# A change to a kernel

A Trainium2 kernel in Tile. Each change is traced through the code before it is run; then its result is given, and at the end why.

## The inputs

From the reference program:

~~~python
D_MODEL = 1024
BATCH = 1
SEQ = 256
DEPTH = 1
SB_HEADS = 8
SB_HEAD_DIM = 64
SB_WIDTH = SB_HEADS * SB_HEAD_DIM
SB_BLOCK = 128
GLA_HEADS = 4
GLA_DK = 64
GLA_DV = 128
GLA_KW = GLA_HEADS * GLA_DK
GLA_VW = GLA_HEADS * GLA_DV
GLA_RANK = 16
GLA_TAU = 16.0
GLA_CHUNK = 64
D_FF = 2816
CONV_WIDTH = 3
EPS = 1e-6
IN_SIZES = (SB_WIDTH, SB_WIDTH, SB_WIDTH,
            GLA_KW, GLA_KW, GLA_VW, GLA_VW,
            GLA_RANK,
            D_MODEL, D_MODEL)
IN_TOTAL = sum(IN_SIZES)
D_POOL = D_MODEL // 2
POOL_WINDOWS = (2, 4, 8, 16)
N_POOL_GROUPS = len(POOL_WINDOWS)
POOL_GROUP_DIM = D_POOL // N_POOL_GROUPS
V_HEAD_DIM = 64
N_HEADS = (D_MODEL // 2) // V_HEAD_DIM
D_ATTN = N_HEADS * V_HEAD_DIM
D_MIX = D_POOL + D_ATTN
QK_NOPE_DIM = 64
QK_ROPE_DIM = 32
QK_DIM = QK_NOPE_DIM + QK_ROPE_DIM
Q_LORA_RANK = D_MODEL // 4
KV_LORA_RANK = D_MODEL // 8
ROPE_THETA = 10000.0
Q_BLOCK = 128
D_IN_PROJ = D_POOL + Q_LORA_RANK + KV_LORA_RANK + QK_ROPE_DIM
N_EXPERTS = 32
def setup_inputs(seed=0):
    out = dict(first_inputs(seed))
    for name, value in second_inputs(seed + 1).items():
        if name != "x":
            out[name + "_2"] = value
    return out
def setup_inputs(seed=0):
    import zlib
    import numpy as np
    out = dict(_drawn_inputs(seed))
    spreads = {}
    factors = {'b_gate': 2.955, 'conv_b': 3.005, 'b_gate_up_2': 8.0, 'b_down_2': 8.0, 'b_router_2': 3.091}
    for name, (base, spread) in spreads.items():
        noise = np.random.default_rng([zlib.crc32(name.encode()), seed]).standard_normal(out[name].shape)
        drawn = base * np.exp(spread * noise) if base else spread * noise
        out[name] = __import__('jax').numpy.asarray(drawn.astype(out[name].dtype))
    for name, factor in factors.items():
        out[name] = (out[name] * factor).astype(out[name].dtype)
    return out
~~~

## The kernel

This version passes the check below. Parts that the changes do not touch are left out, as marked.

~~~python
from contextlib import ExitStack
import numpy as np
import concourse.bass as bass
import concourse.tile as tile
from concourse import mybir
F32 = mybir.dt.float32
F32R = mybir.dt.float32r
BF16 = mybir.dt.bfloat16
I32 = mybir.dt.int32
U32 = mybir.dt.uint32
AF = mybir.ActivationFunctionType
OP = mybir.AluOpType
AX = mybir.AxisListType
PSUM = bass.MemoryType.PSUM
PE = mybir.EngineType.PE
P = 128
T = 256
D = 1024
DC = 8
NF = 22
NE = 32
CAP = 64
EPS = 1e-6
NEG = -1.0e30
RING_A = 3
RING_B = 2
RING_C = 5
RING = RING_A + RING_B + RING_C
QSCALE = 96.0 ** -0.5
ALPHA = 1.702
LIMIT = 7.0
VEC = {}
# ... lines 33 to 38 left out
NVEC = _n
CST = {}
# ... lines 41 to 45 left out
NCST = _n
# ... lines 47 to 52 left out
TWO_PI = 6.283185307179586
MAGIC = 12582912.0
PI_LO = 3.1415925
TWO_PI_PARTS = (6.28125, 0.0019350051879882812, 3.0199159795074593e-07)
W_IN_ORDER = (("gqk", 1536), ("gv", 2048), ("sbq", 0), ("sbk", 512), ("sbv", 1024), ("gr", 2560),
# ... lines 58 to 61 left out
    def put(name, v):
        a, b = CST[name]
        c[:, a:b] = v
    put("suf", np.where(i[:, None] >= i[None, :], -1.0, 0.0))
    same = (i[:, None] // 64) == (i[None, :] // 64)
# ... lines 67 to 141 left out
def build(nc, tc, a, out, dump=lambda name, ap: None, upto=99):
    ctx = ExitStack()
    mm = nc.tensor.matmul
    act = nc.scalar.activation
    vtt = nc.vector.tensor_tensor
    vts = nc.vector.tensor_scalar
    stt = nc.vector.scalar_tensor_tensor
    with ctx:
        enter = ctx.enter_context
        enter(tc.manual_schedule(engines={PE, mybir.EngineType.SP}))
        cp = enter(tc.tile_pool(name="cp", bufs=1))
        ring = [enter(tc.tile_pool(name="ra", bufs=RING_A))] * RING_A
        aux = enter(tc.tile_pool(name="aux", bufs=4, space=PSUM))
        front = ExitStack()
        fenter = front.enter_context
        mmp = fenter(tc.tile_pool(name="mm", bufs=4, space=PSUM))
        hl = fenter(tc.tile_pool(name="hl", side="right", bufs=3))
        fc = fenter(tc.tile_pool(name="fc", side="right", bufs=1))
        rs = fenter(tc.tile_pool(name="rs", side="right", bufs=1))
        phase = ExitStack()
        ctx.push(phase)
        def table(name, after=None):
            phase.close()
            with tc.issue_after(after.ins) if after else ExitStack():
                pre = tc.keep_in_program_order(nc.scalar.preload_act_table_set(name))
            phase.enter_context(tc.issue_after(pre.ins if hasattr(pre, "ins") else pre))
        LNEXP = "natural_log_exp_and_others"
        table(LNEXP)
        def load(pool, name, shape, ap, dt=F32, eng=None):
            t = pool.tile(shape, dt, name=name)
            (eng or nc.sync).dma_start(out=t, in_=ap)
            return t
        def ring_tile():
            ring.append(ring.pop(0))
            return ring[-1].tile([P, 4096], F32, name="w")
        def wload(ap, n=4096):
            t = ring_tile()
            nc.sync.dma_start(out=t[:, :n], in_=ap)
            return t
        def eload(i):
            t = ring_tile()
            cuts = (0, 4096) if i < 6 * NE - 4 else (0, 2048, 4096) if i < 6 * NE - 1 else (0, 2048, 3072, 4096)
            for p, q in zip(cuts, cuts[1:]):
                nc.sync.dma_start(out=t[:, p:q], in_=a["wexp"][i // 6, i % 6, :, p:q])
            return t
        def bank(pool, name):
            return pool.tile([P, 512], F32, name=name)
        xs = ExitStack()
        xp = xs.enter_context(tc.tile_pool(name="xp", side="right", bufs=1))
        xT = xp.tile([P, DC, T], F32, name="xT")
# ... lines 192 to 200 left out
        def vec(name, j=0, n=1):
            s = VEC[name][0]
            return vecs[:, s + j:s + j + n]
        def const(name):
            s, e = CST[name]
            return cst[:, s:e]
        def const2(name):
            s, e = CS2[name]
            return cst2[:, s:e]
        ident = const2("ident")
        ones = cp.tile([P, P], F32, name="ones")
        nc.vector.memset(ones, 1.0)
        nones = fc.tile([P, P], F32, name="nones")
        nc.vector.memset(nones, -1.0)
        def rstd(ps, n, name, y=None):
            u = rs.tile([P, T], F32, name="rs_u")
            l = rs.tile([P, T], F32, name="rs_l")
            if y is None:
                y = rs.tile([P, T], F32, name=name)
# ... lines 220 to 227 left out
        def split(src, n, name="", pool=None):
            shape = [P, n]
            hi = (pool or hl).tile(shape, F32R, name=name + "hi")
            lo = (pool or hl).tile(shape, F32R, name=name + "lo")
            act(hi, src, AF.Copy)
            vtt(lo, src, hi[:].bitcast(F32), op=OP.subtract)
            return hi, lo
        def split3(src, k, n):
            hi = hl.tile([P, 1024], F32R, name="hi")
            lo = hl.tile([P, 1024], F32R, name="lo")
            hv = hi[:].rearrange("p (k n) -> p k n", k=k)
            lv = lo[:].rearrange("p (k n) -> p k n", k=k)
            act(hv, src, AF.Copy)
            vtt(lv, src, hv.bitcast(F32), op=OP.subtract)
            return hv, lv
        def unit_b(ps, hv, lv, xh, xl, nk, start=True, stop=True):
            for k in range(nk):
                mm(ps, hv[:, k, :], xh[:, k, :], start=start and k == 0, stop=False, skip_group_check=True)
                mm(ps, hv[:, k, :], xl[:, k, :], start=False, stop=False, skip_group_check=True)
            for k in range(nk):
                mm(ps, lv[:, k, :], xh[:, k, :], start=False, stop=stop and k == nk - 1, skip_group_check=True)
# ... lines 249 to 279 left out
        def run(gen):
            for _ in gen:
                pass
        def fill(gens, n):
            for _ in range(n):
                while gens:
                    try:
                        next(gens[0])
                        break
                    except StopIteration:
                        gens.pop(0)
        def colsum(sq, nk, ps, start=True, stop=True):
            for k in range(nk):
                mm(ps, ones, sq[:, k, :], start=start and k == 0, stop=stop and k == nk - 1, skip_group_check=True)
        sq = xp.tile([P, DC, T], F32, name="sq")
        xh = xp.tile([P, DC, T], F32R, name="xh")
        xl = xp.tile([P, DC, T], F32R, name="xl")
# ... lines 297 to 304 left out
        ap1 = ats.enter_context(tc.tile_pool(name="ap1", side="right", bufs=1))
        tp = ats.enter_context(tc.tile_pool(name="tp", side="right", bufs=2))
# ... lines 307 to 309 left out
        def s2():
            return ap1.tile([P, 512], F32, name="s2", bufs=3)
        wt = {}
        for j, (name, _) in enumerate(W_IN_ORDER):
            wt[name] = (lambda j=j: wload(a["win"][j].rearrange("p k n -> p (k n)")))
        gqk = ap1.tile([P, 4, T], F32, name="gqk")
        gq, gk = gqk[:, 0:2, :], gqk[:, 2:4, :]
        vv = ap1.tile([P, 4, 512], F32, name="vv")
        gv, sbv = vv[:, 0:2, :], vv[:, 2:4, :]
        qk = ap1.tile([P, 8, T], F32, name="qk")
        sbq, sbk = qk[:, 0:4, :], qk[:, 4:8, :]
        gr = ap1.tile([P, 4, T], F32, name="gr")
        gates = ap1.tile([P, 16, T], F32, name="gates")
        r0 = rs.tile([P, T], F32, name="r0")
        rcol = fc.tile([P, 2], F32, name="rcol")
        r0b = r0[:].unsqueeze(1).to_broadcast([P, 2, T])
        def ev_cols(dst, scale=None):
            def f(j, ps):
                o, i = dst[:, 2 * j:2 * j + 2, :], ps[:].rearrange("p (a t) -> p a t", a=2)
                if scale is None:
                    vtt(o, i, r0b, op=OP.mult)
                else:
                    stt(o, i, scale, r0b, op0=OP.mult, op1=OP.mult)
            return f
        def ev_gqk(j, ps):
            ev_cols((gq, gk)[j], (0.125, None)[j])(0, ps)
        def ev_rows(dst):
            def f(tt, ps):
                act(dst[:, tt, :], ps, AF.Copy, scale=rcol[:, tt:tt + 1])
            return f
        def later(f):
            yield from f()
# ... lines 342 to 349 left out
        wgs = tuple(ap1.tile([P, DC, 16], F32R, name=n) for n in ("wgh", "wgl"))
# ... lines 351 to 354 left out
        gaT = ap1.tile([16, T], F32, name="gaT")
        vtt(gaT, gaps[:16, :T], r0[0:16, :], op=OP.mult)
        rps = bank(aux, "aux")
        for tt in range(2):
# ... lines 359 to 373 left out
        for tt in range(2):
# ... lines 375 to 378 left out
        ls = ap1.tile([P, 2, 256], F32, name="ls")
        act(t1, aps, AF.Abs)
        act(t1, t1, AF.Exp, scale=-1.0)
# ... lines 382 to 390 left out
        cums = ap1.tile([P, 2, 4, 64], F32, name="ls")
# ... lines 392 to 394 left out
        qdki = ap1.tile([P, 4, T], F32, name="qdki")
        qd, ki = qdki[:, 0:2, :], qdki[:, 2:4, :]
        ke = ap1.tile([P, 2, T], F32, name="ke")
        fl = lambda t: (t if isinstance(t, bass.AP) else t[:]).rearrange("p k t -> p (k t)")
        dec = ap1.tile([P, 2, 4], F32, name="dec")
        act(e1, cumf, AF.Exp)
        vtt(fl(qd), fl(gq), e1, op=OP.mult)
        e2 = s2()
        act(e2, cumf, AF.Exp, scale=-1.0)
        vtt(fl(ki), fl(gk), e2, op=OP.mult)
# ... lines 405 to 409 left out
        vtt(fl(ke), fl(gk), e3, op=OP.mult)
        fill(fillers, 2)
        gm = ap1.tile([P, 1, 128], I32, name="gm")
        nc.vector.tensor_copy(gm[:, 0, :], const("glamask"))
        attT = ap1.tile([P, 2, 4, 128], F32, name="attT")
        nc.gpsimd.memset(attT, 0.0)
        kps = bank(aux, "aux")
        for tt in range(2):
# ... lines 418 to 428 left out
        ket = ap1.tile([P, 2, 2, 128], F32, name="ls")
# ... lines 430 to 445 left out
        S = ap1.tile([P, 3, 2, 128], F32, name="S")
# ... lines 447 to 452 left out
        og = [bank(aux, "aux") for _ in range(2)]
# ... lines 454 to 465 left out
        og_s = ap1.tile([P, 2, 2, T], F32, name="gqk")
        gsq = ap1.tile([P, 2, 512], F32, name="attT")
# ... lines 468 to 475 left out
        gl = ap1.tile([P, 2, 512], F32, name="qdki")
# ... lines 477 to 479 left out
        act(gl, gl, AF.Exp, scale=-0.5)
        vtt(gl[:].rearrange("p a b -> p (a b)"), gl[:].rearrange("p a b -> p (a b)"),
            og_s[:].rearrange("p a b t -> p (a b t)"), op=OP.mult)
        bmask = ap1.tile([P, 128], BF16, name="bmask")
        nc.vector.tensor_copy(bmask, const("sbmask"))
        bid = fc.tile([P, 128], BF16, name="bid")
        nc.vector.tensor_copy(bid, ident)
        sh = ap1.tile([P, 4, T], F32R, name="sh")
        sl = ap1.tile([P, 4, T], F32R, name="sl")
        fill(fillers, 5)
        def sb_z(h):
# ... lines 491 to 498 left out
            l = tp.tile([P, 512], F32, name="t1")[:, :384]
            sp = tp.tile([P, 512], F32, name="t2")[:, :384]
# ... lines 501 to 505 left out
        def sb_c(z, sp):
            suf = const("suf")
            mm(z[:, 0:256], suf, sp[:, 0:256], start=False, stop=False, skip_group_check=True)
            mm(z[:, 128:256], nones, sp[:, 256:384], start=False, stop=False, skip_group_check=True)
            mm(z[:, 256:384], suf, sp[:, 256:384], start=False, stop=True, skip_group_check=True)
            w = tp.tile([P, 512], F32, name="t3")[:, :384]
            act(w, z[:, :384], AF.Exp)
            return w
        def sb_o(h, w, ops):
            o = ops[(h % 2) * 64:(h % 2) * 64 + 64, 0:256]
            mm(o, sbv[:, 0, h * 64:(h + 1) * 64], w[:, 0:256], start=True, stop=False, skip_group_check=True)
            mm(o[:, 128:256], sbv[:, 1, h * 64:(h + 1) * 64], w[:, 256:384], start=False, stop=True,
               skip_group_check=True)
        def sb():
            for p in range(4):
                zz = [sb_z(2 * p + i) for i in range(2)]
                yield
                ww = [sb_c(*v) for v in zz]
                yield
                o = bank(mmp, "mm")
                for i in range(2):
                    sb_o(2 * p + i, ww[i], o)
                act(sh[:, p, :], o[:, :T], AF.Copy)
                vtt(sl[:, p, :], o[:, :T], sh[:, p, :].bitcast(F32), op=OP.subtract)
                yield
# ... lines 531 to 535 left out
        for i, _ in enumerate(sb()):
# ... lines 537 to 541 left out
        posi = ap1.tile([P, T], I32, name="posi")
        nc.gpsimd.dma_start(out=posi, in_=a["pos"].to_broadcast([P, T]))
        rope = const("rope")
        cs = fc.tile([P, T], F32, name="cs")
# ... lines 546 to 560 left out
        bg2 = fc.tile([P, 16], F32, name="bg2")
        vts(bg2, vec("b_gate", 0, 16), 0.5, None, op0=OP.mult)
        ghl = xp.tile([P, DC, T], F32R, name="sq")
# ... lines 564 to 576 left out
        yh = ap1.tile([P, DC, T], F32R, name="vv")
        yl = ap1.tile([P, DC, T], F32R, name="qk")
        wv = [w[:].rearrange("p (k n) -> p k n", k=4) for w in wb]
        for c2 in range(4):
# ... lines 581 to 588 left out
            ya = tp.tile([P, 512], F32, name="t1")
            yb = tp.tile([P, 512], F32, name="t2")
# ... lines 591 to 597 left out
        fh = xp.tile([P, DC, T], F32R, name="xh")
        flo = xp.tile([P, DC, T], F32R, name="xl")
        fg = xp.tile([P, DC, T], F32, name="sq")
# ... lines 601 to 603 left out
        def ev_out(t0):
            def f(j, ps):
# ... lines 606 to 610 left out
                q = tp.tile([P, 2, T], F32, name="t3")
# ... lines 612 to 621 left out
        def ffn_split(w, i):
            v = w[:].rearrange("p (k n) -> p k n", k=DC)
            return zip(*[split3(v[:, :, (2 * i + s) * 128:(2 * i + s + 1) * 128], DC, 128) for s in range(2)])
# ... lines 625 to 631 left out
        ring.extend([enter(tc.tile_pool(name="rb", side="left", bufs=RING_B))] * RING_B)
        tp = xs.enter_context(tc.tile_pool(name="fp", side="right", bufs=2))
        table("gelu_apprx_tanh_and_others")
        acc = [bank(aux, "aux") for _ in range(4)]
        apad = [tp.tile([P, T + 2], F32, name="apad%d" % i, bufs=1) for i in range(2)]
# ... lines 637 to 639 left out
        def ffn_pair(j, hv, lv):
# ... lines 641 to 645 left out
            g = tp.tile([P, T], F32, name="ffg")
            vtt(g, ps[:, T:2 * T], rf, op=OP.mult)
            b = tp.tile([P, T], F32, name="ffb")
# ... lines 649 to 653 left out
            hi = tp.tile([P, T], F32R, name="ffh", bufs=4)
            lo = tp.tile([P, T], F32R, name="ffl", bufs=4)
# ... lines 656 to 658 left out
        def ffn_out(k, hv, lv, cs=range(8), first=False, last=False):
            hi, lo = actq[k]
            for c in cs:
                o = acc[c // 2][:, (c % 2) * T:(c % 2 + 1) * T]
                w1 = hv[:, c * 128:(c + 1) * 128]
                w2 = lv[:, c * 128:(c + 1) * 128]
                mm(o, w1, hi, start=first and c % 2 == 0, stop=False, skip_group_check=True)
                mm(o, w1, lo, start=False, stop=False, skip_group_check=True)
                mm(o, w2, hi, start=False, stop=last, skip_group_check=True)
# ... lines 668 to 692 left out
        bX = enter(tc.tile_pool(name="bX", side="left", bufs=1))
        bx = ExitStack()
        b2x = bx.enter_context(tc.tile_pool(name="b2x", side="left", bufs=1))
        X = bX.tile([P, DC, T], F32, name="X")
        vh = b2x.tile([P, DC, T], F32R, name="vh")
        vl = b2x.tile([P, DC, T], F32R, name="vl")
        gfa = fc.tile([P, DC], F32, name="gfa")
# ... lines 700 to 708 left out
        for c2 in range(4):
            q = tp.tile([P, 2, 2, T], F32, name="nsq", bufs=2)
# ... lines 711 to 714 left out
            for i in range(2):
                q_ = tp.tile([P, T], F32, name=("ffh", "ffl")[i], bufs=4)
                vtt(q_, q[:, i, 0, :], q[:, i, 1, :], op=OP.add)
                sums.append(q_)
        y12 = b2x.tile([P, 2, T], F32, name="y12")
        r1, r12 = y12[:, 0, :], y12[:, 1, :]
        r12b = r12.unsqueeze(1).to_broadcast([P, 2, T])
        def norms():
# ... lines 723 to 726 left out
            u12 = tp.tile([P, 2, T], F32, name="u12", bufs=1)
            l12 = tp.tile([P, 2, T], F32, name="l12", bufs=1)
# ... lines 729 to 741 left out
        def ev_qkv(j, ps):
            if j == 0:
                vtt(qkv["qkl"][:, 0:2, :], ps[:].rearrange("p (a t) -> p a t", a=2), r12b, op=OP.mult)
            else:
                vtt(qkv["qkl"][:, 2, :], ps[:, 0:T], r12, op=OP.mult)
                vtt(qkv["kr"], ps[0:64, T:2 * T], r12[0:64, :], op=OP.mult)
# ... lines 748 to 751 left out
        b2 = front.enter_context(tc.tile_pool(name="b2", side="right", bufs=1))
# ... lines 753 to 759 left out
        wexp = [eload(i) for i in range(RING_A + RING_B - 2)]
        qkl = qkv["qkl"] = b2.tile([P, 3, T], F32, name="qkl")
        kr = qkv["kr"] = b2.tile([64, T], F32, name="kr")
        run(head)
        upad = b2.tile([P, 4, T + 16], F32, name="pa")
        nc.gpsimd.memset(upad[:, :, 0:16], 0.0)
        def ev_u(j, ps):
            vtt(upad[:, 2 * j:2 * j + 2, 16:], ps[:].rearrange("p (a t) -> p a t", a=2), r12b, op=OP.mult)
        ufill = [tile_b(w2s[1], DC, vh, vl, ev_u)]
        fill(ufill, 2)
        q2 = b2.tile([P, 3, T], F32, name="diff")
# ... lines 771 to 774 left out
        ra = b2.tile([P, 2, T], F32, name="pt", bufs=2)
        rb = b2.tile([P, 2, T], F32, name="pt", bufs=2)
# ... lines 777 to 779 left out
        act(rb, rb, AF.Exp, scale=-0.5)
# ... lines 781 to 790 left out
        ps = bank(mmp, "mm")
        mm(ps[64:128, 0:T], const("ksel")[0:64, :], kr, start=True, stop=True)
        krd = b2.tile([P, T], F32, name="krd")
        nc.vector.tensor_copy(krd[64:128, :], ps[64:128, 0:T])
        fill(ufill, 9)
        q4 = b2x.tile([P, 8, T], F32, name="vh")
        k4 = b2x.tile([P, 8, T], F32, name="vl")
        for i in range(2):
            nc.vector.tensor_copy(k4[64:128, 4 * i:4 * i + 4, :], krd[64:128, :].unsqueeze(1).to_broadcast([64, 4, T]))
        V = b2.tile([P, 2, 512], F32, name="V")
# ... lines 801 to 818 left out
        for tt in range(2):
# ... lines 820 to 822 left out
        sA = b2.tile([P, 4, T + 16], F32, name="pb")
        sB = b2.tile([P, 4, T + 16], F32, name="pc")
        W = T + 16
# ... lines 826 to 830 left out
        tmp = b2.tile([P, 4, 16], F32, name="ptmp")
        diff = b2.tile([P, 4, T], F32, name="diff")
        yp = b2.tile([P, 4, T], F32, name="pc")
# ... lines 834 to 839 left out
        q3 = b2.tile([P, 4, T], F32, name="pb")
        mh = b2.tile([P, DC, T], F32R, name="wq")
        ml = b2.tile([P, DC, T], F32R, name="ml")
# ... lines 843 to 864 left out
        bmla = b2.tile([P, 128], BF16, name="bmla")
        nc.vector.tensor_copy(bmla, const("mlamask"))
        def mla_s(h):
# ... lines 868 to 872 left out
            mx = b2.tile([P, 2], F32, name="mx", bufs=3)
# ... lines 874 to 876 left out
            pr = b2.tile([P, 384], F32, name="pr", bufs=3)
            sm = b2.tile([P, 2], F32, name="sm", bufs=3)
# ... lines 879 to 884 left out
        def mla_t(pr):
            ps = bank(mmp, "mm")
            for i in range(3):
                nc.tensor.transpose(ps[:, i * 128:(i + 1) * 128], pr[:, i * 128:(i + 1) * 128], ident)
            pt = b2.tile([P, 384], F32, name="pt", bufs=2)
            nc.scalar.copy(pt, ps[:, 0:384])
            return pt
        def mla_o(p, pts):
            ops = bank(mmp, "mm")
            for st_ in range(2):
                for i in range(2):
                    h = 2 * p + i
                    o = ops[i * 64:i * 64 + 64, 128 * st_:256]
                    mm(o, V[:, st_, h * 64:(h + 1) * 64], pts[i][:, 256 * st_:256 + 128 * st_], start=st_ == 0,
                       stop=st_ == 1, skip_group_check=True)
            act(q3[:, p, :], ops[:, 0:T], AF.Square)
            act(mh[:, 4 + p, :], ops[:, 0:T], AF.Copy, scale=vec("out_attn", p))
            stt(ml[:, 4 + p, :], ops[:, 0:T], vec("out_attn", p), mh[:, 4 + p, :].bitcast(F32),
                op0=OP.mult, op1=OP.subtract)
# ... lines 904 to 918 left out
        def out_part(half, ys, first):
            for k in range(4):
                kc = 4 * half + k
                hi, lo = split(wo2[half][:, k * 1024:(k + 1) * 1024], 1024)
                for tt in range(2):
                    s_ = slice(tt * 128, (tt + 1) * 128)
                    for nh in range(2):
                        n_ = slice(nh * 512, (nh + 1) * 512)
                        for part in range(3):
                            mm(ys[tt][nh], (mh, ml, mh)[part][:, kc, s_], (hi, hi, lo)[part][:, n_],
                               start=first and k == 0 and part == 0, stop=k == 3 and part == 2, skip_group_check=True)
                    yield
        def residual():
            for tt in range(2):
                for c in range(DC):
                    mm(yb[tt][c // 4][:, (c % 4) * 128:(c % 4 + 1) * 128], X[:, c, tt * 128:(tt + 1) * 128], ident,
                       start=c % 4 == 0, stop=False, skip_group_check=True)
                yield
        pm_ = pool_mix()
        hd = heads()
        res = residual()
        outp = [out_part(0, yb, False)]
        next(pm_)
        for step, _ in enumerate(hd):
# ... lines 943 to 947 left out
            if prs_done[0] and len(wexp) < RING_A + RING_B + 1:
                bx.close()
                ring[:0] = [enter(tc.tile_pool(name="rc", side="left", bufs=1))]
# ... lines 951 to 955 left out
        x2m = bX.tile([P, 2, D], F32, name="X")
        x2 = x2m
        for tt in range(2):
# ... lines 959 to 962 left out
        for _ in range(3):
            next(op1)
        sta = bank(mmp, "mm")
        for tt in range(2):
# ... lines 967 to 969 left out
        rt_ = b2.tile([P, 2], F32, name="rt_")
        vts(rt_, sta[:, 0:2], 1.0 / 512, EPS, op0=OP.mult, op1=OP.add)
        act(rt_, rt_, AF.Ln)
        act(rt_, rt_, AF.Exp, scale=-0.5)
        for tt in range(2):
            for nh in range(2):
                n_ = slice(nh * 512, (nh + 1) * 512)
                stt(x2m[:, tt, n_], ya[tt][nh], rt_[:, tt:tt + 1], x2[:, tt, n_], op0=OP.mult, op1=OP.add)
        dump("x2", x2m)
        front.close()
        ring[:0] = [enter(tc.tile_pool(name="rd", side="left", bufs=RING_C - 1))] * (RING_C - 1)
        mo = enter(tc.tile_pool(name="mo", side="right", bufs=1))
        rt = ExitStack()
        rp = rt.enter_context(tc.tile_pool(name="rp", side="right", bufs=1))
        pm = rt.enter_context(tc.tile_pool(name="pm", bufs=4, space=PSUM))
        bgu = load(mo, "bgu", [P, 512], a["bgu"])
        bdn = load(mo, "bdn", [NE, D], a["bdn"])
        while len(wexp) < RING:
            wexp.append(eload(len(wexp)))
        def token_rstd(name, src, junk):
            ss = mo.tile([P, 2, 2], F32, name="ss")
            for tt in range(2):
                for nh in range(2):
                    act(junk, src(tt, nh), AF.Square, accum_out=ss[:, tt, nh:nh + 1])
            u = mo.tile([P, 2], F32, name="tr_u")
            l = mo.tile([P, 2], F32, name="tr_l")
            r = mo.tile([P, 2], F32, name=name)
            vtt(u, ss[:, :, 0], ss[:, :, 1], op=OP.add)
            vts(u, u, 1.0 / D, EPS, op0=OP.mult, op1=OP.add)
            act(l, u, AF.Ln)
            act(r, l, AF.Exp, scale=-0.5)
            vtt(l, r, r, op=OP.mult)
            vtt(l, l, u, op=OP.mult)
            vts(l, l, -0.5, 1.5, op0=OP.mult, op1=OP.add)
            vtt(r, r, l, op=OP.mult)
            return r
        hT = rp.tile([P, 2, DC, 128], F32, name="hT")
        lps = bank(pm, "pm")
        for tt in range(2):
# ... lines 1009 to 1015 left out
        for tt in range(2):
# ... lines 1017 to 1019 left out
        for tt in range(2):
            for nh in range(2):
                mm(y[tt][nh], ident, x2m[:, tt, nh * 512:(nh + 1) * 512], start=True, stop=False, skip_group_check=True)
        rm = token_rstd("rm", lambda tt, nh: x2m[:, tt, nh * 512:(nh + 1) * 512],
                        rp.tile([P, 512], F32, name="junk"))
        lg = rp.tile([P, 2, NE], F32, name="lg")
        for tt in range(2):
            stt(lg[:, tt, :], lps[:, tt * NE:(tt + 1) * NE], rm[:, tt:tt + 1], br, op0=OP.mult, op1=OP.add)
        dump("lg", lg)
        mx = rp.tile([P, 2, 8], F32, name="rmx")
        ix = rp.tile([P, 2, 8], U32, name="rix")
        ixf = rp.tile([P, 2, 4], F32, name="rixf")
        g4 = rp.tile([P, 2, 4], F32, name="g4")
        gs = rp.tile([P, 2], F32, name="gs")
        for tt in range(2):
# ... lines 1035 to 1041 left out
        oh = rp.tile([P, 8, NE], F32, name="roh")
        og = rp.tile([P, 8, NE], F32, name="rog")
        flat8 = lambda t: t[:].rearrange("p a b -> p (a b)").unsqueeze(2).to_broadcast([P, 8, NE])
        vtt(oh, const2("iota32").unsqueeze(1).to_broadcast([P, 8, NE]), flat8(ixf), op=OP.is_equal)
        vtt(og, oh, flat8(g4), op=OP.mult)
        M = rp.tile([P, 2, NE], F32, name="M")
        G = mo.tile([P, 2, NE], F32, name="G")
        nc.vector.tensor_reduce(M, oh[:].rearrange("p (t k) e -> p t e k", t=2), axis=AX.X, op=OP.add)
        nc.vector.tensor_reduce(G, og[:].rearrange("p (t k) e -> p t e k", t=2), axis=AX.X, op=OP.add)
        ps = bank(pm, "pm")
        uex = const2("uex")
        mm(ps[:, 0:32], uex, M[:, 0, :], start=True, stop=True)
        mm(ps[:, 32:64], ones, M[:, 0, :], start=True, stop=False)
        mm(ps[:, 32:64], uex, M[:, 1, :], start=False, stop=True)
        mm(ps[:, 64:96], ones, M[:, 0, :], start=True, stop=False)
        mm(ps[:, 64:96], ones, M[:, 1, :], start=False, stop=True)
        pos = mo.tile([P, 2, NE], F32, name="pos1")
        stt(pos[:].rearrange("p a e -> p (a e)"), ps[:, 0:64], 1.0, M[:].rearrange("p a e -> p (a e)"),
            op0=OP.add, op1=OP.mult)
        cf = mo.tile([1, 3, NE], F32, name="cf")
        over = mo.tile([1, 6], F32, name="over")
        word = mo.tile([1, 6], I32, name="word")
        for b in range(3):
            stt(cf[:, b, :], ps[0:1, 64:96], float((b + 1) * CAP), const2("pow2")[0:1, :], op0=OP.is_gt, op1=OP.mult)
        nc.vector.tensor_reduce(over, cf[:].rearrange("p b (h e) -> p (b h) e", h=2), axis=AX.X, op=OP.add)
        nc.vector.tensor_copy(word, over)
        rt.close()
        wk = enter(tc.tile_pool(name="wk", side="right", bufs=1))
        wi = enter(tc.tile_pool(name="wi", side="right", bufs=1))
        pgu = enter(tc.tile_pool(name="pgu", bufs=1, space=PSUM))
        pg = enter(tc.tile_pool(name="pg", bufs=2, space=PSUM))
        iota = const2("iota")
        stash = [wi.tile([P, 512], F32, name="um%d" % i) for i in range(3)]
        for t in stash:
            nc.gpsimd.memset(t, 0.0)
        for nh in range(2):
            nc.sync.dma_start(out=stash[nh][0:1, :], in_=a["gfin"][:, nh * 512:(nh + 1) * 512])
        def onehots(es, scale, name, block=0):
            t = wk.tile([P, 2, len(es) * CAP], F32, name=name)
            for i, e in enumerate(es):
                for tt in range(2):
                    nc.gpsimd.tensor_scalar(t[:, tt, i * CAP:(i + 1) * CAP], iota[:, block * CAP:(block + 1) * CAP],
                                            pos[:, tt, e:e + 1], scale(e, tt), op0=OP.is_equal, op1=OP.mult)
            return t
        def rcol(e, tt):
            return rm[:, tt:tt + 1]
        def gcol(e, tt):
            return G[:, tt, e:e + 1]
        def gather(xg, oh, n, part):
            per = 512 // n
            ps = bank(pg, "tr")
            for j in range(per):
                for tt in range(2):
                    c = part * per + j
                    mm(ps[:, j * n:(j + 1) * n], x2m[:, tt, c * 128:(c + 1) * 128], oh[:, tt, :], start=tt == 0,
                       stop=tt == 1)
            cs_ = slice(part * per, (part + 1) * per)
            vtt(xg[:, cs_, :], ps[:].rearrange("p (a b) -> p a b", a=per),
                gf2[:, cs_].unsqueeze(2).to_broadcast([P, per, n]), op=OP.mult)
        def scatter(og, ot):
            ops = bank(pg, "tr")
            for tt in range(2):
                nc.tensor.transpose(ops[:, tt * 128:(tt + 1) * 128], og[:, tt, :], ident)
            nc.scalar.copy(ot, ops[:, 0:T])
        def hidden(e, xg, wg, wu, um):
            gu = [bank(pgu, "g"), bank(pgu, "u")]
            for i, ws in enumerate((wg, wu)):
                for hf in range(2):
                    q = 32 * (2 * i + hf)
                    mm(gu[i][hf * 64:hf * 64 + 64, :], ident[q:q + 32, q + e:q + e + 1].to_broadcast([32, CAP]),
                       bgu[q:q + 32, :], start=True, stop=False, skip_group_check=True)
                for k in range(DC):
                    for hf in range(2):
                        mm(gu[i][hf * 64:hf * 64 + 64, :], xg[:, k, :],
                           ws[k // 4][:, (k % 4) * D + hf * 512:(k % 4) * D + (hf + 1) * 512],
                           start=False, stop=k == DC - 1, skip_group_check=True)
                t = wk.tile([P, 512], F32, name="sg")
                if i == 0:
                    vts(um, gu[0], LIMIT, None, op0=OP.min)
                    act(t, um, AF.Sigmoid, scale=ALPHA)
                    vtt(um, um, t, op=OP.mult)
                else:
                    vts(t, gu[1], LIMIT, -LIMIT, op0=OP.min, op1=OP.max)
                    stt(um, t, 1.0, um, op0=OP.add, op1=OP.mult)
        def turn(um, at=None):
            ps = bank(pg, "tr")
            for j in range(4):
                nc.tensor.transpose(ps[:, j * 128:(j + 1) * 128], um[:, j * 128:(j + 1) * 128], ident)
            if at is None:
                at = wk.tile([P, 4, 2, CAP], F32, name="sg")
            nc.scalar.copy(at[:], ps[:].rearrange("p (a b c) -> p a b c", a=4, b=2))
            return at
        def down(at, wd):
            ps = bank(pg, "tr")
            for k in range(DC):
                for dh in range(2):
                    mm(ps[dh * 64:dh * 64 + 64, :], at[:, k % 4, k // 4, :],
                       wd[k // 4][:, (k % 4) * D + dh * 512:(k % 4) * D + (dh + 1) * 512],
                       start=k == 0, stop=k == DC - 1, skip_group_check=True)
            return ps
        def down_half(at, wdh):
            ps = bank(pg, "tr")
            for k in range(DC):
                r_ = slice((k % 2) * 64, (k % 2) * 64 + 64)
                mm(ps[r_, :], at[:, k % 4, k // 4, :], wdh[:, k * 512:(k + 1) * 512], start=k < 2, stop=k >= DC - 2,
                   skip_group_check=True)
            return ps
        def over_if(e, block):
            w = words[2 * (block - 1) + e // 16]
            return tc.If(((w >> (e % 16)) & 1) > 0, preferred_fallthrough_block=False)
        def over_hidden(e, wg, wu, oh, block=1, check=True):
            with over_if(e, block) if check else ExitStack():
                oh_ = onehots([e], rcol, "ohy", block) if oh is None else oh
                xg_ = wi.tile([P, DC, CAP], F32, name="xgx")
                gather(xg_, oh_, CAP, 0)
                hidden(e, xg_, wg, wu, stash[block - 1])
                if block < 3:
                    over_hidden(e, wg, wu, None, block + 1)
        def over_down(e, wd, block=1, check=True):
            with over_if(e, block) if check else ExitStack():
                ot_ = wi.tile([P, T], F32, name="otx")
                scatter(onehots([e, e], gcol, "og", block), ot_)
                st_ = stash[block - 1]
                at_ = turn(st_)
                for dh, ps in enumerate(down_half(at_, w) for w in wd) if e == NE - 1 else ((None, down(at_, wd)),):
                    nc.scalar.copy(st_, ps)
                    for tt in range(2):
                        for d_ in range(2) if dh is None else (dh,):
                            r_ = slice(d_ * 64, d_ * 64 + 64) if dh is None else slice(0, 128)
                            mm(y[tt][d_], ot_[r_, tt * 128:(tt + 1) * 128], st_[r_, :], start=False, stop=False,
                               skip_group_check=True)
                if block < 3:
                    over_down(e, wd, block + 1)
        def pair_onehots(e):
            return onehots([e, e + 1], rcol, "oh"), onehots([e, e + 1], gcol, "og")
        def combine(ot, ds, tt, rows=slice(0, 128), halves=(0, 1)):
            for dh in halves:
                mm(y[tt][dh], ot[rows, tt * 128:(tt + 1) * 128], ds[rows, dh * 512:(dh + 1) * 512], start=False,
                   stop=False, skip_group_check=True)
        def xg_tile():
            return wk.tile([P, DC, 2 * CAP], F32, name="xg")
        def ot_tile():
            return wk.tile([P, T], F32, name="ot", bufs=2)
        oh, og = pair_onehots(0)
        xg = xg_tile()
        for part in range(2):
            gather(xg, oh, 2 * CAP, part)
        ot = ot_tile()
        scatter(og, ot)
        gt = wi.tile([P, T], F32, name="otx")
        ps = bank(pg, "tr")
        for tt in range(2):
            nc.tensor.transpose(ps[0:NE, tt * 128:(tt + 1) * 128], G[:, tt, :], ident)
        nc.scalar.copy(gt[0:NE, :], ps[0:NE, 0:T])
        words = None
        pend = None
        for e in range(NE):
            while len(wexp) < 6 * e + 6:
                wexp.append(eload(len(wexp)))
            wg, wu, wd = (wexp[6 * e + 2 * i:6 * e + 2 * i + 2] for i in range(3))
            odd = e % 2
            um = wk.tile([P, 512], F32, name="um")
            if e > 0:
                ohx = onehots([e], rcol, "ohx", 1)
            hidden(e, xg[:, :, odd * CAP:(odd + 1) * CAP], wg, wu, um)
            if e == 0:
                for tt in range(2):
                    for nh in range(2):
                        mm(y[tt][nh], gt[0:NE, tt * 128:(tt + 1) * 128], bdn[:, nh * 512:(nh + 1) * 512], start=False, stop=False,
                           skip_group_check=True)
                gfin = mo.tile([P, D], F32, name="bdn")
                for nh in range(2):
                    ps = bank(pg, "tr")
                    mm(ps, ones[0:1, :], stash[nh][0:1, :], start=True, stop=True)
                    nc.scalar.copy(gfin[:, nh * 512:(nh + 1) * 512], ps)
                _, words = nc.values_load_multi_w_load_instructions(word, min_val=0, max_val=65535)
            if e == NE - 1:
                with over_if(e, 1):
                    over_hidden(e, wg, wu, ohx, check=False)
                    over_down(e, wd, check=False)
            elif e > 0:
                over_hidden(e, wg, wu, ohx)
            while len(wexp) < min(6 * e + 4 + RING, 6 * NE):
                wexp.append(eload(len(wexp)))
            if e == 0:
                at = turn(um)
            elif not odd:
                combine(*pend, 0)
                at = turn(um)
                combine(*pend, 1)
            elif e + 1 < NE:
                oh, og = pair_onehots(e + 1)
                xg = xg_tile()
                gather(xg, oh, 2 * CAP, 0)
                at = turn(um)
                gather(xg, oh, 2 * CAP, 1)
                ot_next = ot_tile()
                scatter(og, ot_next)
            else:
                combine(ot, ds, 0, slice(0, 64))
                at = turn(um, wk.tile([P, 4, 2, 2 * CAP], F32, name="xg")[:, :, :, 0:CAP])
                combine(ot, ds, 1, slice(0, 64))
                ot_last = ot_tile()
                scatter(onehots([e, e], gcol, "og"), ot_last)
            if not odd:
                ds = wk.tile([P, D], F32, name="ds")
            if e < NE - 1:
                ps = down(at, wd)
                for dh in range(2):
                    nc.scalar.copy(ds[odd * 64:odd * 64 + 64, dh * 512:(dh + 1) * 512], ps[dh * 64:dh * 64 + 64, :])
            if 0 < e < NE - 1:
                over_down(e, wd)
            if e == NE - 2:
                with over_if(0, 1):
                    w = [eload(i) for i in range(4)]
                    over_hidden(0, w[0:2], w[2:4], None, check=False)
                    for i in range(2):
                        nc.sync.dma_start(out=w[i], in_=a["wexp"][0, 4 + i])
                    over_down(0, w[0:2], check=False)
            while len(wexp) < min(6 * e + 6 + RING, 6 * NE):
                wexp.append(eload(len(wexp)))
            if odd and e + 1 < NE:
                pend = (ot, ds)
                ot = ot_next
        ds = wk.tile([P, D], F32, name="ds")
        ss = mo.tile([P, 2, 2], F32, name="ss")
        junk = wk.tile([P, 512], F32, name="sg")
        res = [[stash[0], stash[2]], [stash[1], wk.tile([P, 512], F32, name="um")]]
        table(LNEXP, nc.scalar.copy(ds[:, 0:512], down_half(at, wd[0])))
        ps = down_half(at, wd[1])
        nc.scalar.copy(ds[:, 512:768], ps[:, 0:256])
        nc.vector.tensor_copy(ds[:, 768:1024], ps[:, 256:512])
        for tt in range(2):
            combine(ot_last, ds, tt, halves=(0,))
            act(junk, y[tt][0], AF.Square, accum_out=ss[:, tt, 0:1])
            vtt(res[tt][0], y[tt][0], gfin[:, 0:512], op=OP.mult)
        for tt in range(2):
            combine(ot_last, ds, tt, halves=(1,))
        u, b, r, l = (mo.tile([P, 2], F32, name=n) for n in ("fin_u", "fin_b", "fin_r", "fin_l"))
        vts(b, ss[:, :, 0], 1.0 / D, EPS, op0=OP.mult, op1=OP.add)
        for tt in range(2):
# ... lines 1283 to 1291 left out
        for tt in range(2):
# ... lines 1293 to 1296 left out
def kernel(**inputs):
    import concourse.bacc as _bacc
    from concourse.bass_utils import run_bass_kernel_spmd as _run
    nc = _bacc.Bacc("TRN2", target_bir_lowering=False, num_devices=1)
    arrays = layout(inputs)
    a = {k: nc.dram_tensor("in_" + k, v.shape, mybir.dt.from_np(v.dtype), kind="ExternalInput").ap()
         for k, v in arrays.items()}
    out = nc.dram_tensor("out_0", (1, T, D), F32, kind="ExternalOutput").ap()
    with tile.TileContext(nc) as tc:
        build(nc, tc, a, out)
    r = _run(nc, [{"in_" + k: v for k, v in arrays.items()}], core_ids=[0])
    return r.results[0]["out_0"]
~~~

## The check

Each version is built for the chip and then run in the instruction-level simulator with its race detector on. The run must end, and the outputs must be finite and agree with the reference within bounds. A version can fail by a data race, a semaphore race, a deadlock, NaN or inf, wrong values, a read of memory that it has not written, or a refusal by the build. The simulator fills memory that was never written with NaN and refuses most reads of bytes that still belong to an earlier tile. Tile gives a tile its slot at its first write; tiles of one tag take their slots in the order in which the code first writes them, while other ready work may be reordered; a deadlock over slots is found when the kernel is built. The race detector takes semaphore waits and drains, with what follows from them, as order. Queue order serves between TensorE's matmuls and transposes, except in the row-tile case below; on another engine it does not order a compute instruction's write after an earlier compute instruction's read, whatever the distance. It also counts as data races, when nothing orders them, two engines on one PSUM bank and 32-partition quadrant, reads included; two matmuls from different row tiles of one tiling mode into one bank and quadrant; and two Pool instructions in which different Q7 cores both read or both write the same 16 partitions, the cores being counted from each operand's start partition. A wait on an engine's compute instruction covers its earlier compute instructions. Most reads of SBUF or PSUM bytes last written under another tensor's name are refused, padding included.

## Change 1, to the kernel above

~~~diff
--- before.py
+++ after.py
@@ -167,9 +167,9 @@
             phase.enter_context(tc.issue_after(pre.ins if hasattr(pre, "ins") else pre))
         LNEXP = "natural_log_exp_and_others"
         table(LNEXP)
-        def load(pool, name, shape, ap, dt=F32, eng=None):
-            t = pool.tile(shape, dt, name=name)
-            (eng or nc.sync).dma_start(out=t, in_=ap)
+        def load(pool, name, shape, ap, rows=P):
+            t = pool.tile(shape, F32, name=name)
+            nc.sync.dma_start(out=t if rows == P else t[0:rows, :], in_=ap)
             return t
         def ring_tile():
             ring.append(ring.pop(0))
@@ -983,7 +983,6 @@
         rp = rt.enter_context(tc.tile_pool(name="rp", side="right", bufs=1))
         pm = rt.enter_context(tc.tile_pool(name="pm", bufs=4, space=PSUM))
         bgu = load(mo, "bgu", [P, 512], a["bgu"])
-        bdn = load(mo, "bdn", [NE, D], a["bdn"])
         while len(wexp) < RING:
             wexp.append(eload(len(wexp)))
         def token_rstd(name, src, junk):
@@ -1059,25 +1058,21 @@
         stt(pos[:].rearrange("p a e -> p (a e)"), ps[:, 0:64], 1.0, M[:].rearrange("p a e -> p (a e)"),
             op0=OP.add, op1=OP.mult)
         cf = mo.tile([1, 3, NE], F32, name="cf")
-        over = mo.tile([1, 6], F32, name="over")
-        word = mo.tile([1, 6], I32, name="word")
+        over = mo.tile([1, 7], F32, name="over")
+        word = mo.tile([1, 7], I32, name="word")
         for b in range(3):
             stt(cf[:, b, :], ps[0:1, 64:96], float((b + 1) * CAP), const2("pow2")[0:1, :], op0=OP.is_gt, op1=OP.mult)
-        nc.vector.tensor_reduce(over, cf[:].rearrange("p b (h e) -> p (b h) e", h=2), axis=AX.X, op=OP.add)
+        nc.vector.tensor_reduce(over[:, 0:6], cf[:].rearrange("p b (h e) -> p (b h) e", h=2), axis=AX.X, op=OP.add)
+        vtt(over[:, 6:7], over[:, 0:1], over[:, 1:2], op=OP.add)
         nc.vector.tensor_copy(word, over)
         rt.close()
         wk = enter(tc.tile_pool(name="wk", side="right", bufs=1))
-        wi = enter(tc.tile_pool(name="wi", side="right", bufs=1))
         pgu = enter(tc.tile_pool(name="pgu", bufs=1, space=PSUM))
         pg = enter(tc.tile_pool(name="pg", bufs=2, space=PSUM))
         iota = const2("iota")
-        stash = [wi.tile([P, 512], F32, name="um%d" % i) for i in range(3)]
-        for t in stash:
-            nc.gpsimd.memset(t, 0.0)
-        for nh in range(2):
-            nc.sync.dma_start(out=stash[nh][0:1, :], in_=a["gfin"][:, nh * 512:(nh + 1) * 512])
-        def onehots(es, scale, name, block=0):
-            t = wk.tile([P, 2, len(es) * CAP], F32, name=name)
+        def onehots(es, scale, name, block=0, t=None):
+            if t is None:
+                t = wk.tile([P, 2, len(es) * CAP], F32, name=name)
             for i, e in enumerate(es):
                 for tt in range(2):
                     nc.gpsimd.tensor_scalar(t[:, tt, i * CAP:(i + 1) * CAP], iota[:, block * CAP:(block + 1) * CAP],
@@ -1149,28 +1144,27 @@
         def over_if(e, block):
             w = words[2 * (block - 1) + e // 16]
             return tc.If(((w >> (e % 16)) & 1) > 0, preferred_fallthrough_block=False)
-        def over_hidden(e, wg, wu, oh, block=1, check=True):
-            with over_if(e, block) if check else ExitStack():
-                oh_ = onehots([e], rcol, "ohy", block) if oh is None else oh
-                xg_ = wi.tile([P, DC, CAP], F32, name="xgx")
-                gather(xg_, oh_, CAP, 0)
-                hidden(e, xg_, wg, wu, stash[block - 1])
-                if block < 3:
-                    over_hidden(e, wg, wu, None, block + 1)
-        def over_down(e, wd, block=1, check=True):
-            with over_if(e, block) if check else ExitStack():
-                ot_ = wi.tile([P, T], F32, name="otx")
-                scatter(onehots([e, e], gcol, "og", block), ot_)
-                st_ = stash[block - 1]
-                at_ = turn(st_)
-                for dh, ps in enumerate(down_half(at_, w) for w in wd) if e == NE - 1 else ((None, down(at_, wd)),):
-                    nc.scalar.copy(st_, ps)
-                    for tt in range(2):
-                        for d_ in range(2) if dh is None else (dh,):
-                            r_ = slice(d_ * 64, d_ * 64 + 64) if dh is None else slice(0, 128)
-                            mm(y[tt][d_], ot_[r_, tt * 128:(tt + 1) * 128], st_[r_, :], start=False, stop=False,
-                               skip_group_check=True)
-                if block < 3:
+        def over_hidden(e, w, block=1):
+            onehots([e], rcol, "", block, oh_x)
+            gather(xg_x, oh_x, CAP, 0)
+            hidden(e, xg_x, w[0:2], w[2:4], stash[block - 1])
+            if block < 3:
+                with over_if(e, block + 1):
+                    over_hidden(e, w, block + 1)
+        def over_down(e, wd, block=1):
+            onehots([e, e], gcol, "", block, og_x)
+            scatter(og_x, ot_x)
+            st_ = stash[block - 1]
+            at_ = turn(st_)
+            for dh, ps in enumerate(down_half(at_, w) for w in wd) if e == NE - 1 else ((None, down(at_, wd)),):
+                nc.scalar.copy(st_, ps)
+                for tt in range(2):
+                    for d_ in range(2) if dh is None else (dh,):
+                        r_ = slice(d_ * 64, d_ * 64 + 64) if dh is None else slice(0, 128)
+                        mm(y[tt][d_], ot_x[r_, tt * 128:(tt + 1) * 128], st_[r_, :], start=False, stop=False,
+                           skip_group_check=True)
+            if block < 3:
+                with over_if(e, block + 1):
                     over_down(e, wd, block + 1)
         def pair_onehots(e):
             return onehots([e, e + 1], rcol, "oh"), onehots([e, e + 1], gcol, "og")
@@ -1182,18 +1176,18 @@
             return wk.tile([P, DC, 2 * CAP], F32, name="xg")
         def ot_tile():
             return wk.tile([P, T], F32, name="ot", bufs=2)
+        bdn = load(wk, "ds", [P, D], a["bdn"], rows=NE)
+        gt = ot_tile()
         oh, og = pair_onehots(0)
         xg = xg_tile()
         for part in range(2):
             gather(xg, oh, 2 * CAP, part)
         ot = ot_tile()
         scatter(og, ot)
-        gt = wi.tile([P, T], F32, name="otx")
         ps = bank(pg, "tr")
         for tt in range(2):
             nc.tensor.transpose(ps[0:NE, tt * 128:(tt + 1) * 128], G[:, tt, :], ident)
         nc.scalar.copy(gt[0:NE, :], ps[0:NE, 0:T])
-        words = None
         pend = None
         for e in range(NE):
             while len(wexp) < 6 * e + 6:
@@ -1201,26 +1195,17 @@
             wg, wu, wd = (wexp[6 * e + 2 * i:6 * e + 2 * i + 2] for i in range(3))
             odd = e % 2
             um = wk.tile([P, 512], F32, name="um")
-            if e > 0:
-                ohx = onehots([e], rcol, "ohx", 1)
+            if e == NE - 1:
+                for nh in range(2):
+                    ps = bank(pg, "tr")
+                    mm(ps, ones[0:1, :], gfin[0:1, nh * 512:(nh + 1) * 512], start=True, stop=True)
+                    nc.scalar.copy(gfin[:, nh * 512:(nh + 1) * 512], ps)
             hidden(e, xg[:, :, odd * CAP:(odd + 1) * CAP], wg, wu, um)
             if e == 0:
                 for tt in range(2):
                     for nh in range(2):
-                        mm(y[tt][nh], gt[0:NE, tt * 128:(tt + 1) * 128], bdn[:, nh * 512:(nh + 1) * 512], start=False, stop=False,
+                        mm(y[tt][nh], gt[0:NE, tt * 128:(tt + 1) * 128], bdn[0:NE, nh * 512:(nh + 1) * 512], start=False, stop=False,
                            skip_group_check=True)
-                gfin = mo.tile([P, D], F32, name="bdn")
-                for nh in range(2):
-                    ps = bank(pg, "tr")
-                    mm(ps, ones[0:1, :], stash[nh][0:1, :], start=True, stop=True)
-                    nc.scalar.copy(gfin[:, nh * 512:(nh + 1) * 512], ps)
-                _, words = nc.values_load_multi_w_load_instructions(word, min_val=0, max_val=65535)
-            if e == NE - 1:
-                with over_if(e, 1):
-                    over_hidden(e, wg, wu, ohx, check=False)
-                    over_down(e, wd, check=False)
-            elif e > 0:
-                over_hidden(e, wg, wu, ohx)
             while len(wexp) < min(6 * e + 4 + RING, 6 * NE):
                 wexp.append(eload(len(wexp)))
             if e == 0:
@@ -1249,15 +1234,28 @@
                 ps = down(at, wd)
                 for dh in range(2):
                     nc.scalar.copy(ds[odd * 64:odd * 64 + 64, dh * 512:(dh + 1) * 512], ps[dh * 64:dh * 64 + 64, :])
-            if 0 < e < NE - 1:
-                over_down(e, wd)
             if e == NE - 2:
-                with over_if(0, 1):
-                    w = [eload(i) for i in range(4)]
-                    over_hidden(0, w[0:2], w[2:4], None, check=False)
-                    for i in range(2):
-                        nc.sync.dma_start(out=w[i], in_=a["wexp"][0, 4 + i])
-                    over_down(0, w[0:2], check=False)
+                spare = ring_tile()
+                stash = [spare[:, i * 512:(i + 1) * 512] for i in range(4)]
+                gfin = spare[:, 2048:3072]
+                xg_x = spare[:, 3072:3584].rearrange("p (k n) -> p k n", k=DC)
+                oh_x = spare[:, 3584:3712].rearrange("p (a n) -> p a n", a=2)
+                og_x = spare[:, 3712:3968].rearrange("p (a n) -> p a n", a=2)
+                ot_x = stash[3][:, 0:T]
+                nc.sync.dma_start(out=gfin[0:1, :], in_=a["gfin"])
+                _, any_ = nc.values_load_multi_w_load_instructions(word[:, 6:7], min_val=0, max_val=131070)
+                with tc.If(any_[0] > 0, preferred_fallthrough_block=False):
+                    _, words = nc.values_load_multi_w_load_instructions(word[:, 0:6], min_val=0, max_val=65535)
+                    nc.gpsimd.memset(spare[:, 0:2048], 0.0)
+                    wx = [ring_tile() for _ in range(4)]
+                    for x in range(NE):
+                        with over_if(x, 1):
+                            for i in range(4):
+                                nc.sync.dma_start(out=wx[i], in_=a["wexp"][x, i])
+                            over_hidden(x, wx)
+                            for i in range(2):
+                                nc.sync.dma_start(out=wx[i], in_=a["wexp"][x, 4 + i])
+                            over_down(x, wx[0:2])
             while len(wexp) < min(6 * e + 6 + RING, 6 * NE):
                 wexp.append(eload(len(wexp)))
             if odd and e + 1 < NE:
@@ -1266,7 +1264,7 @@
         ds = wk.tile([P, D], F32, name="ds")
         ss = mo.tile([P, 2, 2], F32, name="ss")
         junk = wk.tile([P, 512], F32, name="sg")
-        res = [[stash[0], stash[2]], [stash[1], wk.tile([P, 512], F32, name="um")]]
+        res = [stash[0:2], stash[2:4]]
         table(LNEXP, nc.scalar.copy(ds[:, 0:512], down_half(at, wd[0])))
         ps = down_half(at, wd[1])
         nc.scalar.copy(ds[:, 512:768], ps[:, 0:256])
~~~

### Trace

**Step 1. The hunks in order.**
- `load` loses `dt` and `eng`, gains `rows`, and writes `t[0:rows, :]`.
- The `bdn` load leaves pool `mo`.
- `over` and `word` grow to 7 columns; column 6 is the sum of columns 0 and 1.
- Pool `wi`, its three `stash` tiles, their memsets and the `gfin` DMAs go. `onehots` may take a given tile.
- `over_hidden` and `over_down` write `oh_x`, `xg_x`, `og_x`, `ot_x` and `stash`, and take their `If` from the caller.
- `bdn` becomes a `wk` tile under tag `ds`; `gt` becomes an `ot` tile (two slots).
- The per-expert overflow calls go. `gfin` is broadcast at e = 31.
- At e = 30 a block takes `spare = ring_tile()` and, inside an `If`, `wx = [ring_tile() for _ in range(4)]`, then loops over all 32 experts.
- `res` becomes views of `spare`.

**Step 2. `load`.** Do the remaining callers fit the new signature? The printed call for `bgu` has shape `[P, 512]` and passes neither `dt` nor `eng`, so it does. Callers in the lines left out cannot be judged. `bdn` is `[P, D]` with rows 0 to 31 written, and its reader takes `bdn[0:NE, ...]`, so the other 96 rows are never read.

**Step 3. `over` and `word`.** Is column 6 written before `tensor_copy(word, over)`? `tensor_reduce(over[:, 0:6], ...)` writes six columns and `vtt(over[:, 6:7], ...)` the seventh, both on VectorE; Tile orders the dependent reads. Each half is at most 65535, so the sum is at most 131070, exact in fp32 (the Trainium skill puts exactness below 2^24). An overflow into block 2 or 3 implies one into block 1, so testing columns 0 and 1 is enough.

**Step 4. Tag `ds`, one slot.** `bdn` takes the slot by its DMA. Its last reader is the bias matmul after `hidden` at e = 0. The next `ds` tile is first written by the copies after `down` at e = 0, later than that matmul on TensorE. The slot is released in time.

**Step 5. Tag `ot`, two slots.** `gt = ot_tile()` is created first, but `scatter(og, ot)` writes `ot` first and `gt` follows with `nc.scalar.copy(gt[0:NE, :], ...)`. Both fit. The third tile is `ot_next` at e = 1, written after the e = 0 bias matmul that last reads `gt`. No cycle there.

**Step 6. The views of `spare`.** Do the columns stay apart and inside 4096? `stash` covers 0 to 2048, `gfin` 2048 to 3072, `xg_x` 3072 to 3584 (8 x 64), `oh_x` 3584 to 3712 (2 x 64), and `og_x` 3712 to 3968 (2 x 128). `ot_x` lies in `stash[3]`; `stash[block - 1]` uses only 0 to 2, so there is no clash. `gather` with n = 64 has per = 8 and fills all of `xg_x`. The GpSimd writes are to SBUF only.

**Step 7. `gfin`.** The DMA writes row 0 of 1024 columns. At e = 31 the matmul reads `gfin[0:1, ...]`, and the ScalarE copy then overwrites all 128 rows of the same half. Row 0 of the second half is untouched by the first copy. Every later read is of written bytes. `res` slots are written before use, whether or not the `If` ran.

**Step 8. Ring slots.** How many tiles must be alive at once? The pools are `ra` 3, `rb` 2, `rc` 1 and `rd` `RING_C - 1` = 4, ten slots, as `RING` says. `ring_tile` rotates a ten-entry list, so allocation n uses the pool of allocation n - 10, once all are entered.

Loads by hand. At e = 0, `6 * e + 4 + RING` gives 14 after `hidden` and `6 * e + 6 + RING` gives 16 at the end: loads 10 to 13 replace 0 to 3 (wg, wu), then 14 and 15 replace 4 and 5. At a middle trip, e = 15, the counts are 104 and 106: 100 to 103 replace 90 to 93, then 104 and 105 replace 94 and 95. At e = 29 they are 188 and 190. At e = 30 the first `while` stops at min(194, 192) = 192, so loads 190 and 191 replace 180 and 181. The ring then holds 182 to 191.

**Step 9. The block at e = 30.** Which of those are finished? Expert 30 has `wu` = 182, 183 and `wd` = 184, 185; its `hidden` and `down(at, wd)` both precede the block. Four slots come free. Loads 186 to 191 are expert 31's six halves, already written by SP in program order and read only by `hidden`, `down_half` at e = 31 and after the loop.

The new requests are:
- `spare` takes 182's place, first written by `nc.sync.dma_start(out=gfin[0:1, :], ...)`.
- `wx[0]`, `wx[1]`, `wx[2]` take the places of 183, 184, 185.
- `wx[3]` falls on the pool of 186.

The removed code asked for four, `w = [eload(i) for i in range(4)]`, which made 6 + 4 = 10. The new code makes 6 + 1 + 4 = 11.

**Step 10. Can `wx[3]` get a slot some other way?** `spare` stays alive to the end, because `gfin` and `res` are views of it. `wx[0]` to `wx[2]` are rewritten and read through x = 31. With 186 to 191 still unread, all ten slots are held, whatever pool is chosen. The first write of `wx[3]` is `nc.sync.dma_start(out=wx[i], in_=a["wexp"][x, i])` with x = 0 and i = 3, inside the `If`. It needs 186 released, and that release follows TensorE's reads in `hidden` at e = 31. TensorE and SP are under `manual_schedule`, and the `If` is a discrete unit ahead of e = 31, so those matmuls cannot come first. The DMA waits for matmuls that lie behind the block that needs the DMA. Data does not matter: the slot is demanded at build time.

**Step 11. The rest of the loop.** Experts x = 0 to 31 reload `wx` after reads that Tile orders. x = 31 takes the `down_half` branch over both halves, as its weights did before. Nothing else fails ahead of step 10.

**Step 12. Weighing.** The one certain fault is the eleventh live ring tile against ten slots, on every schedule. The forecast is a slot deadlock reported by the build; a refusal caused by an unseen `load` caller is the only smaller risk ahead of it.

Verdict before the run: it deadlocks (chance of passing: 4 in 100).

### Result

The version deadlocked.

~~~text
DeadlockException: Deadlock detected!
Tile w_8739 (needed by I-8675, BassTileConditionalBlock from kernel.py::1247) is waiting for a slot of tag 'w' (without tag= or offset=, a tile's tag is its name) of pool 'rd' (bufs=4); all of that tag's slots are held by w_8503, w_8505, w_8569, w_8572.
If the tiles on a line above must be live at the same time, raise bufs= for their tag or give some of them another tag.
  line 1303, in kernel: with tile.TileContext(nc) as tc:
~~~

## Trying a fix

Steps 8 to 10 found this fault. The message's waiting tile w_8739 is `wx[3]`; its pool 'rd' has bufs=4, and the four holders w_8503, w_8505, w_8569 and w_8572 are loads 186 to 189. Conditional block I-8675 needs an eleventh live tile from ten slots.

~~~diff
--- before.py
+++ after.py
@@ -1191,7 +1191,7 @@
         pend = None
         for e in range(NE):
-            while len(wexp) < 6 * e + 6:
+            while len(wexp) < 6 * e + 4:
                 wexp.append(eload(len(wexp)))
-            wg, wu, wd = (wexp[6 * e + 2 * i:6 * e + 2 * i + 2] for i in range(3))
+            wg, wu = (wexp[6 * e + 2 * i:6 * e + 2 * i + 2] for i in range(2))
             odd = e % 2
             um = wk.tile([P, 512], F32, name="um")
@@ -1207,6 +1207,7 @@
                         mm(y[tt][nh], gt[0:NE, tt * 128:(tt + 1) * 128], bdn[0:NE, nh * 512:(nh + 1) * 512], start=False, stop=False,
                            skip_group_check=True)
-            while len(wexp) < min(6 * e + 4 + RING, 6 * NE):
+            while len(wexp) < min(6 * e + 4 + RING, 6 * NE - (e == NE - 2)):
                 wexp.append(eload(len(wexp)))
+            wd = wexp[6 * e + 4:6 * e + 6]
             if e == 0:
                 at = turn(um)
@@ -1257,5 +1258,5 @@
                                 nc.sync.dma_start(out=wx[i], in_=a["wexp"][x, 4 + i])
                             over_down(x, wx[0:2])
-            while len(wexp) < min(6 * e + 6 + RING, 6 * NE):
+            while len(wexp) < min(6 * e + 6 + RING, 6 * NE - (e == NE - 2)):
                 wexp.append(eload(len(wexp)))
             if odd and e + 1 < NE:
~~~

Load 191 now follows `hidden` at e = 31. At the block only 186 to 190 are live, so `spare` and the four `wx` tiles take the slots of 181 to 185. Load 191 then falls on 186's place, already read. `wd` is sliced after that load. The ring count closes at ten; a second fault inside the never-yet-built block, in its views or nested conditions, is the main remaining risk. Chance of passing: 77 in 100.

The patched version passed the check.

The run confirms that ten slots suffice once load 191 waits until after `hidden` at e = 31; the patched version was not run on a chip. The patch cures the fault for the check and keeps the change. It gives up the early issue of load 191, which now waits for expert 31's reads of 186. A tile for `spare` outside the ring is another place, if SBUF space allows. Matching w_8739 and its holders to tiles rests partly on left-out lines.

## Why change 1 failed

When all slots of its tag and pool are held, a tile that a block needs gets one only when an earlier tile is released, and a release follows that tile's last use. Where every holder still has a use that has to stay behind the block, as under `manual_schedule` here, the wait cannot end. Tile finds this when the kernel is built. Before the change the stash lay in `wi`, outside the ring, so the block's four tiles and expert 31's six filled the ten slots exactly.

On a chip. The build stops while the instructions are being ordered, so no program exists and nothing reaches a chip.

The trace in hindsight. The forecast was right. Steps 8 to 10 decided it, and they hold: the load counts recompute from the two bounds in the loop, and the message agrees in pool and number of holders.

Step 2 left the unseen callers of `load` open; the patched version keeps the new signature, so they fit. Step 11 leans on the left-out `layout` for expert 31's halves. The checks of `ds`, `ot`, `spare` and `gfin` are consistent with the patched version. Whether the overflow branch was taken in that run is not printed.

To carry over. When a change takes extra tiles from a prefetch ring inside a conditional block, count the prefetched tiles that still have a use that has to stay behind the block, as under `manual_schedule` here, and add every other ring tile that must be live in the block at the same time: if the sum exceeds the ring's slots, the block cannot get its tiles. Where the ring spans several pools, compare pool by pool as well.
